# A change to a kernel

A Trainium2 kernel in Tile. Each change is traced through the code before it is run; then its result is given, and at the end why.

## The inputs

From the reference program:

~~~python
D_MODEL = 1024
BATCH = 1
SEQ = 256
DEPTH = 1
DEC_BATCH = 1
DEC_SEQ = 256
PAST_LEN = 128
GRID_W = 64
N_MEM = 256
MLSTM_HEADS = 4
MLSTM_DH = D_MODEL // 8
MLSTM_W = MLSTM_HEADS * MLSTM_DH
MLSTM_CHUNK = 128
ATTN_DH = 128
ATTN_HEADS = D_MODEL // ATTN_DH
KV_HEADS = 2
ATTN_GROUP = ATTN_HEADS // KV_HEADS
ATTN_W = ATTN_HEADS * ATTN_DH
Q_BLOCK = 128
ROPE_AXIS_DIM = ATTN_DH // 2
ROPE_THETA = 10000.0
MEM_HEADS = 4
MEM_DH = 128
MEM_W = MEM_HEADS * MEM_DH
N_BRANCH = 3
D_FF = ((8 * D_MODEL // 3 + 127) // 128) * 128
CONV_W = 3
DEEPNORM_ALPHA = (2.0 * DEPTH) ** 0.25
DEEPNORM_BETA = (8.0 * DEPTH) ** -0.25
LN_EPS = 1e-5
IN_SPLITS = (MLSTM_W, MLSTM_W, MLSTM_W, MLSTM_W, 4 * MLSTM_HEADS,
             ATTN_W, KV_HEADS * ATTN_DH, KV_HEADS * ATTN_DH, MEM_W, N_BRANCH * D_MODEL)
IN_W = sum(IN_SPLITS)
kernel_name = "hybrid_mlstm_gqa_mem_encoder"
~~~

The reference program's inputs, by name, type and shape:

~~~text
x_prompt: float32 [1, 256, 1024]
x_sample: float32 [1, 256, 1024]
mem_prompt: float32 [1, 256, 1024]
mem_sample: float32 [1, 256, 1024]
ln_in_g: float32 [1024]
ln_in_b: float32 [1024]
w_in: float32 [1, 1024, 7184]
mlstm_gate_bias: float32 [1, 16]
mlstm_conv_w: float32 [1, 3, 1024]
mlstm_conv_b: float32 [1, 1024]
mlstm_norm_g: float32 [1, 512]
attn_q_norm_g: float32 [1, 128]
attn_k_norm_g: float32 [1, 128]
w_mem_kv: float32 [1, 1024, 1024]
w_branch_mlstm: float32 [1, 512, 1024]
w_branch_attn: float32 [1, 1024, 1024]
w_branch_mem: float32 [1, 512, 1024]
w_out: float32 [1, 1024, 1024]
ln1_g: float32 [1, 1024]
ln1_b: float32 [1, 1024]
w_ffn_up: float32 [1, 1024, 5632]
ffn_conv_w: float32 [1, 3, 5632]
ffn_conv_b: float32 [1, 5632]
w_ffn_down: float32 [1, 2816, 1024]
ln2_g: float32 [1, 1024]
ln2_b: float32 [1, 1024]
~~~

## The kernel

This version passes the check below. Parts that the changes do not touch are left out, as marked.

~~~python
import math
from collections import deque
from contextlib import ExitStack
import numpy as np
import concourse.bass as bass
import concourse.tile as tile
from concourse import mybir
from concourse.masks import make_identity
from concourse._compat import with_exitstack
F32 = mybir.dt.float32
F32R = mybir.dt.float32r
AF = mybir.ActivationFunctionType
ALU = mybir.AluOpType
AX = mybir.AxisListType
P = 128
D = 1024
KT = D // P
T = 256
NT = 512
NTT = NT // P
HM = 4
# ... lines 22 to 24 left out
DFF = 2816
NF = DFF // P
EPS = 1e-5
ALPHA = 2.0 ** 0.25
SCALE = DH ** -0.5
# ... lines 30 to 43 stand in the diff
        self.pd = pool("pd", 4, space=bass.MemoryType.PSUM)
        self.pa = pool("pa", 4, space=bass.MemoryType.PSUM)
        self.dram = pool("dram", 1, space=bass.MemoryType.DRAM)
        self.jobs = []
        self.side = deque()
    def a(self, name, dtype=F32):
        return self.acts.tile([P, 512], dtype, tag="a", name=name)
    def ps(self, name, dense=False):
        if dense:
            return self.pd.tile([P, 512], F32, tag="pd", name=name)
        return self.pa.tile([P, 512], F32, tag="pa", name=name)
    def sm(self, shape, tag, bufs=2):
        return self.small.tile(shape, F32, tag=tag, name=tag, bufs=bufs)
    def split(self, src, name, scale=None):
        nc = self.nc
        hi, lo = self.a(f"{name}h", F32R), self.a(f"{name}l", F32R)
        n = src.free_size()
        h, l = hi[:, :n], lo[:, :n]
        if scale is None:
            nc.scalar.copy(h, src)
            nc.vector.tensor_tensor(l, src, h.bitcast(F32), op=ALU.subtract)
        else:
            nc.scalar.activation(h, src, AF.Copy, scale=scale)
            nc.vector.scalar_tensor_tensor(
# ... lines 68 to 74 stand in the diff
        nc.sync.dma_start(
            raw[:, :n].rearrange("p (k c) -> p k c", k=nk),
            w[k0 * P : (k0 + nk) * P, c0 : c0 + ncol].rearrange("(k p) c -> p k c", p=P),
# ... lines 78 to 85 stand in the diff
            out, in_, self.mhalf.to_broadcast(list(in_.shape)), op=ALU.pow
        )
    def mm3(self, ps, lh, ll, rh, rl, first, last):
        mm = self.nc.tensor.matmul
        mm(ps, lh, rh, start=first, stop=False)
        mm(ps, lh, rl, start=False, stop=False)
        mm(ps, ll, rh, start=False, stop=last)
    def stat(self, chunk, sub, x, evac, name, k0=0):
        def run():
            wh, wl = chunk()
            ps = self.ps(name, dense=True)
            nk = wh.shape[1]
            c = slice(sub * P, sub * P + P)
            for k in range(nk):
                xh, xl = x[k0 + k]
                self.mm3(ps, wh[:, k, c], wl[:, k, c], xh, xl, k == 0, k == nk - 1)
# ... lines 102 to 129 stand in the diff
                    ts = slice(t * P, t * P + P)
                    for kk in range(2):
                        k = 2 * c + kk
                        xh, xl = x[k]
                        mm = self.nc.tensor.matmul
                        o = box[t][:, :ncol]
                        mm(o, xh[:, ts], wh[:, kk, :], start=(k == 0), stop=False)
                        mm(o, xh[:, ts], wl[:, kk, :], start=False, stop=False)
# ... lines 138 to 146 stand in the diff
    def add_flush(self):
        self.jobs.append((None, self.flush))
    def run_jobs(self):
# ... lines 150 to 165 stand in the diff
        make_identity(nc, self.ident)
        self.anti = cst.tile([P, P], F32, name="anti")
        nc.gpsimd.memset(self.anti, 0.0)
        nc.gpsimd.affine_select(
# ... lines 170 to 177 stand in the diff
        for sgn in (1, -1):
            m = cst.tile([P, P], F32, name=f"mask{sgn}")
            nc.gpsimd.memset(m, 0.0)
            nc.gpsimd.affine_select(
# ... lines 182 to 184 left out
            self.mask.append(m)
    def late_constants(self):
        nc, io, cst = self.nc, self.io, self.cst
        rows = self.a("rows")[:56, :].rearrange("p (j c) -> p j c", j=4)
        nc.vector.memset(rows, 0.0)
        for j in range(3):
            nc.sync.dma_start(rows[0:44, j, :], io["ffn_conv_w"][0, j].rearrange("(f p) -> f p", p=P))
            nc.sync.dma_start(rows[44:52, j, :], io["mlstm_conv_w"][0, j].rearrange("(f p) -> f p", p=P))
        nc.sync.dma_start(rows[0:44, 3, :], io["ffn_conv_b"][0].rearrange("(f p) -> f p", p=P))
        nc.sync.dma_start(rows[44:52, 3, :], io["mlstm_conv_b"][0].rearrange("(f p) -> f p", p=P))
        nc.sync.dma_start(rows[52:56, 0, :], io["mlstm_norm_g"][0].rearrange("(f p) -> f p", p=P))
        ps = self.ps("colp")
# ... lines 197 to 207 left out
        for which, nm in (("q", "attn_q_norm_g"), ("k", "attn_k_norm_g")):
# ... lines 209 to 219 left out
    def gains(self, g, b):
        out = []
        for v in (g, b):
            v = v[0] if len(v.shape) == 2 else v
            t = [self.a("gain") for _ in range(2)]
            for h in range(2):
                self.nc.sync.dma_start(t[h], v[h * 512 : h * 512 + 512].partition_broadcast(P))
            out.append(t)
        return out
    def layer_norm(self, y, gb):
        nc = self.nc
        st = self.sm([P, 2, 6], "lnst")
        for h in range(2):
            nc.vector.bn_stats(st[:, h, :], y[h])
        mv = self.sm([P, 2], "lnmv")
        nc.vector.bn_aggr(mv, st.rearrange("p a b -> p (a b)"))
        r = self.sm([P, 2], "lnr")
        nc.vector.tensor_scalar(r[:, 0:1], mv[:, 1:2], EPS, None, op0=ALU.add)
        self.rsqrt(r[:, 1:2], r[:, 0:1])
        for h in range(2):
            nc.vector.scalar_tensor_tensor(
                y[h], y[h], mv[:, 0:1], gb[0][h], op0=ALU.subtract, op1=ALU.mult
            )
            nc.vector.scalar_tensor_tensor(
                y[h], y[h], r[:, 1:2], gb[1][h], op0=ALU.mult, op1=ALU.add
            )
    def transposed(self, rows, name):
        out = []
        for f in range(KT):
            ps = self.ps(f"{name}p{f}")
            for t in range(NTT):
                nc_in = rows[t][f // 4][:, (f % 4) * P : (f % 4) * P + P]
# ... lines 252 to 270 stand in the diff
        q, prob, probT, o = {}, {}, {}, {}
        def scores(h, g):
            ps = self.ps(f"sc{h}{g}")
            kh, kl = kparts(h)
            qh, ql = q[h]
            ks = slice(g * T, g * T + T)
            for qt in range(2):
                qs = slice(g * T + qt * P, g * T + qt * P + P)
                self.mm3(ps[:, qt * T : qt * T + T], qh[:, qs], ql[:, qs], kh[:, ks], kl[:, ks], True, True)
            s3 = ps.rearrange("p (a b) -> p a b", a=2)
            nm = self.sm([P, 2], "nmax", 4)
            nc.vector.tensor_reduce(nm, s3, axis=AX.X, op=ALU.max, negate=True)
            p = self.a("prob")
            rs = self.sm([P, 2], "rsum", 4)
            for qt in range(2):
                nc.scalar.activation(
                    p[:, qt * T : qt * T + T], s3[:, qt, :], AF.Exp,
# ... lines 288 to 316 left out
        steps = []
        n = len(units)
        for i in range(-1, n + 2):
            def f(i=i):
                if i + 1 < n and units[i + 1][1] == 0:
                    q[units[i + 1][0]] = qparts(units[i + 1][0])
                if i >= 2:
                    values(*units[i - 2])
                if 0 <= i - 1 < n:
                    turn(*units[i - 1])
                if 0 <= i < n:
                    scores(*units[i])
# ... lines 329 to 331 left out
        def f(i, ps):
            nc = self.nc
            w = [self.col[:, j, 44 + i : 45 + i] for j in range(4)]
            y = self.a("mcv")
            self.conv(y, ps, w)
            th = self.a("mth")
            nc.scalar.activation(th, y, AF.Tanh, scale=0.5)
            o = self.a(f"mqk{i}")
            nc.vector.scalar_tensor_tensor(o, th, 1.0, y, op0=ALU.add, op1=ALU.mult)
            out[i] = o
        return f
    def conv(self, y, ps, w):
        nc = self.nc
        nc.scalar.activation(y, ps, AF.Identity, bias=w[3], scale=w[1])
        y3 = y.rearrange("p (g t) -> p g t", g=2)
        p3 = ps.rearrange("p (g t) -> p g t", g=2)
# ... lines 348 to 353 left out
    def mlstm_inputs(self):
        nc = self.nc
        self.vx = []
        for t in range(NTT):
            v = self.vpool.tile([P, HM, DH + 1], F32, name=f"vx{t}")
            nc.gpsimd.memset(v[:, :, DH : DH + 1], 1.0)
            self.vx.append(v)
        self.oT = {}
        self.gates = {}
    def ev_vog(self, b):
        def f(t, ps):
            nc = self.nc
            vx = self.vx[t]
            if b == 0:
                nc.scalar.copy(vx[:, 0:3, 0:DH], ps[:, 0:384].rearrange("p (h d) -> p h d", h=3))
                return
            if b == 1:
                nc.scalar.copy(vx[:, 3, 0:DH], ps[:, 0:P])
                self.oT[t] = self.a(f"oT{t}")
# ... lines 373 to 380 stand in the diff
                    ps[:, 312 + 8 * d : 320 + 8 * d].rearrange("p (y h) -> p y h", y=2),
                    self.gbias[:, 8 * d : 8 * d + 8].rearrange("p (y h) -> p y h", y=2),
                    op=ALU.add,
                )
            self.gates[t] = g
        return f
    def mlstm_steps(self, qk, hT):
        nc = self.nc
# ... lines 389 to 410 stand in the diff
            nc.vector.scalar_tensor_tensor(lf, fp, 0.0, e, op0=ALU.min, op1=ALU.subtract)
            bl, c, cm = tile8("m_bl"), tile8("m_c"), tile8("m_cm")
            nc.vector.tensor_tensor_scan(bl, keep, lf, 0.0, op0=ALU.mult, op1=ALU.add)
            nc.vector.tensor_tensor(c, li, bl, op=ALU.subtract)
            nc.vector.tensor_tensor_scan(cm, drop, c, 0.0, op0=ALU.add, op1=ALU.max)
            v4 = lambda t: t.rearrange("p (g c i) -> p g c i", g=2, c=2)
            blv, cv, cmv = v4(bl), v4(c), v4(cm)
            cx = self.cst.tile([8, 2], F32, name="m_cx")
            mp = self.cst.tile([8, 2], F32, name="m_mp")
            nc.vector.tensor_scalar(cx, cmv[:, :, 0, P - 1], 0.0, None, op0=ALU.max)
            nc.vector.tensor_tensor(mp, blv[:, :, 0, P - 1], cx, op=ALU.add)
            M = tile8("m_M")
            Mv = v4(M)
            nc.vector.tensor_scalar(Mv[:, :, 0, :], cmv[:, :, 0, :], 0.0, None, op0=ALU.max)
            wt = tile8("m_wt")
# ... lines 426 to 433 left out
            fl, nM = tile8("m_fl"), e
            nc.vector.tensor_tensor(fl, bl, M, op=ALU.add)
            nc.scalar.activation(fl, fl, AF.Exp, scale=-1.0)
            nc.vector.tensor_scalar(nM, M, -1.0, None, op0=ALU.mult)
            ps = self.ps("colsT")
            for i, q in enumerate((c, wt, fl, nM)):
                for ch in range(4):
                    j = i * 4 + ch
                    nc.tensor.transpose(ps[:, j * 8 : j * 8 + 8], q[:, ch * P : ch * P + P], self.ident[:8, :8])
            cols = self.cst.tile([P, 4, 4, 8], F32, name="m_cols")
            nc.scalar.copy(cols.rearrange("p a b c -> p (a b c)"), ps[:, 0:128])
            ps2 = self.ps("colsB")
            flip = self.cst.tile([P, 16, 4], F32, name="m_flip")
            nc.vector.tensor_copy(flip, cols.rearrange("p a b c -> p (a b) c")[:, :, 4:8])
            nc.tensor.matmul(ps2[:, 0:64], self.anti, flip.rearrange("p a b -> p (a b)"), start=True, stop=True)
# ... lines 449 to 459 stand in the diff
                ps = self.ps(f"kn{t}")
                for h in range(HM):
                    nc.tensor.transpose(ps[:, h * P : h * P + P], qk[4 + h][:, t * P : t * P + P], self.ident)
                kw = self.a("kw")
                w = colq(1, d, t)
                for h in range(HM):
                    nc.vector.tensor_scalar(
                        kw[:, h * P : h * P + P], ps[:, h * P : h * P + P], w[:, h : h + 1], SCALE * 0.25,
                        op0=ALU.mult, op1=ALU.mult,
                    )
                C = self.vpool.tile([P, HM, DH + 1], F32, tag="C", name=f"C{g}{d}", bufs=2)
                for hp in range(2):
# ... lines 472 to 478 left out
                    nc.scalar.copy(
                        C[:, 2 * hp : 2 * hp + 2, :], pc[:, 0:258].rearrange("p (h d) -> p h d", h=2)
                    )
                S["C", g, d] = C
# ... lines 483 to 507 stand in the diff
                ps = self.ps(f"st{t}")
                for h in range(HM):
                    nc.tensor.matmul(
                        ps[:, h * P : h * P + P], qk[4 + h][:, t * P : t * P + P], qk[h][:, t * P : t * P + P],
                        start=True, stop=True,
                    )
                for d in range(2):
                    p = S["p", t, d]
                    nc.vector.scalar_tensor_tensor(p, ps, SCALE * 0.25, p, op0=ALU.mult, op1=ALU.mult)
            return f
        def out(t, h):
            g, c = t // 2, t % 2
            ds = 0 if c == 1 else 1
            def f():
# ... lines 522 to 542 left out
                hs = S["h", t][:, h * P : h * P + P]
# ... lines 544 to 548 left out
        def norm(t):
            def f():
                hm = S["h", t]
                mv = self.sm([P, HM, 2], "hmv")
                for h in range(HM):
                    st = self.sm([P, 6], "hst", 4)
                    nc.vector.bn_stats(st, hm[:, h * P : h * P + P])
                    nc.vector.bn_aggr(mv[:, h, :], st)
                r = self.sm([P, HM], "hr")
                nc.vector.tensor_scalar(r, mv[:, :, 1], EPS, None, op0=ALU.add)
                self.rsqrt(r, r)
                for h in range(HM):
                    nc.vector.tensor_scalar(
                        hm[:, h * P : h * P + P], hm[:, h * P : h * P + P], mv[:, h, 0:1], r[:, h : h + 1],
                        op0=ALU.subtract, op1=ALU.mult,
                    )
                nc.vector.scalar_tensor_tensor(hm, self.oT[t], 1.0, hm, op0=ALU.add, op1=ALU.mult)
            return f
        def turn(h):
            def f():
                ps = self.ps(f"hmT{h}")
                for t in range(NTT):
                    nc.tensor.transpose(
                        ps[:, t * P : t * P + P], S["h", t][:, h * P : h * P + P], self.ident
# ... lines 573 to 584 stand in the diff
        def f(t, ps):
            nc = self.nc
            x = self.a("rx")
            nc.scalar.copy(x, ps)
            for col, nh, which, sink, (mul, add) in parts:
                n = nh * P
                xs = x[:, col : col + n]
                if which is None:
                    sink(t, xs)
                    continue
                def step(xs=xs, n=n, nh=nh, which=which, sink=sink, mul=mul, add=add):
                    x3 = xs.rearrange("p (h d) -> p h d", h=nh)
                    t1 = self.a("rt1")
                    t2 = self.a("rt2")
                    nc.scalar.activation(t1[:, :n], xs, AF.Square)
# ... lines 600 to 610 left out
                    for s in range(2):
                        pick = lambda z, s: z.rearrange("p (h x s d) -> p h x s d", h=nh, x=2, s=2)[:, :, :, s, :]
                        tbs = tb[:, 1, :].rearrange("p (x s d) -> p x s d", x=2, s=2)[:, :, s, :]
                        nc.vector.tensor_tensor(
                            pick(t2[:, :n], s), pick(xs, 1 - s),
                            tbs.unsqueeze(1).to_broadcast([P, nh, 2, 32]), op=ALU.mult,
                        )
                    nc.vector.tensor_tensor(t1[:, :n], t1[:, :n], t2[:, :n], op=ALU.add)
                    for h in range(nh):
                        nc.vector.tensor_scalar(
                            t2[:, h * P : h * P + P], t1[:, h * P : h * P + P], ss[:, h : h + 1], None, op0=ALU.mult
                        )
                    sink(t, t2)
                self.side.append(step)
        return f
    def build(self):
# ... lines 627 to 660 stand in the diff
        def cross():
            self.side.extend(
                self.attend(
                    range(HC), lambda h: qcT.pop(h), lambda h: kcT[h],
                    lambda h, g, kt: [z[:, h * P : h * P + P] for z in vc[2 * g + kt]], hcT,
                )
            )
        self.add(cross)
# ... lines 669 to 679 left out
        def v_sink(t, r):
            if t % 2 == 0:
                va[t // 2] = [self.a(f"va{t // 2}", F32R) for _ in range(2)]
            hi, lo = [z[:, (t % 2) * T : (t % 2) * T + T] for z in va[t // 2]]
# ... lines 684 to 710 left out
            def f(i, ps):
                s = sig[i]
                if first:
                    merged[i] = self.a(f"mg{i}")
                    nc.vector.scalar_tensor_tensor(merged[i], s, 1.0, ps, op0=ALU.add, op1=ALU.mult)
                    return
                nc.vector.scalar_tensor_tensor(s, s, 1.0, ps, op0=ALU.add, op1=ALU.mult)
                nc.vector.tensor_tensor(merged[i], merged[i], s, op=ALU.add)
                if last:
                    merged[i] = self.split(merged[i], f"mgs{i}")
            return f
        def branch(n, w, hT, nk, first, last, name):
            a, b = [], []
            keep, self.jobs = self.jobs, a
            self.add_stat(w_in, C_G + n * D, KT, xT, ev_gate, f"g{name}")
            self.jobs = b
            self.add_stat(w, 0, KT, [LazyPair(hT, i) for i in range(nk)], ev_branch(first, last), f"b{name}")
            self.jobs = keep
            for p, q in zip(a, b):
                self.jobs += [p, q]
        branch(2, io["w_branch_mem"][0], hcT, HC, True, False, "c")
        qk = {}
        self.add(self.mlstm_inputs)
        self.add_stat(w_in, C_QK, 8, xT, self.ev_conv_silu(qk), "qk")
        for b, (c0, n) in enumerate(((C_V, 384), (C_V + 384, 328), (C_V + 712, 328))):
            self.add_nat(w_in, c0, n, xT, self.ev_vog(b), f"vog{b}")
        self.add_flush()
        self.add(lambda: self.side.extend(self.mlstm_steps(qk, hmT)))
        branch(1, io["w_branch_attn"][0], haT, HA, False, False, "a")
# ... lines 740 to 746 stand in the diff
        def load_y():
            for t in range(NTT):
                y[t] = []
                for h in range(2):
                    r = self.a(f"y{t}{h}")
                    nc.sync.dma_start(r, xd[t, h])
                    y[t].append(r)
            y["gb"] = self.gains(io["ln1_g"], io["ln1_b"])
        def residual(t, h, ps):
            nc.vector.scalar_tensor_tensor(y[t][h], y[t][h], ALPHA, ps, op0=ALU.mult, op1=ALU.add)
# ... lines 757 to 773 stand in the diff
                    mm(ps, xh[:, ts], wl[:, k % 2, :], start=False, stop=False)
# ... lines 775 to 782 stand in the diff
            def ev(i, ps):
                w = [self.col[:, j, which * NF + f : which * NF + f + 1] for j in range(4)]
                u = self.a("up")
                self.conv(u, ps, w)
                if which == 0:
                    nc.scalar.activation(u, u, AF.Gelu_apprx_tanh)
                    up[f] = u
                    return
                hf[f] = self.a(f"hf{f}")
# ... lines 792 to 798 stand in the diff
        acc = {}
        hs = {}
# ... lines 801 to 806 stand in the diff
            mm = nc.tensor.matmul
            mm(o, xh[:, ts], wh[:, 0, cs], start=(f == 0), stop=False)
            mm(o, xh[:, ts], wl[:, 0, cs], start=False, stop=False)
            mm(o, xl[:, ts], wh[:, 0, cs], start=False, stop=(f == NF - 1))
        dn = [self.chunk(w_dn, f, 1, 0, D) for f in range(NF)]
        def down(f):
            def run():
                if f == 0:
# ... lines 815 to 833 stand in the diff
                        down_mm(f, t, half, *parts[f])
                for half in range(2):
                    residual(t, half, acc[t, half])
                self.layer_norm(y[t], gb2)
                dst = io["out"][t // 2]
                for half in range(2):
                    nc.sync.dma_start(
# ... lines 841 to 850 stand in the diff
    def __iter__(self):
        return iter(self.d[self.i])
class LazyItem(LazyPair):
    pass
@with_exitstack
def encoder(ctx: ExitStack, tc: tile.TileContext, io):
    Encoder(ctx, tc, io).build()
_INS = [
    "x_prompt", "x_sample", "mem_prompt", "mem_sample", "ln_in_g", "ln_in_b", "w_in",
# ... lines 860 to 863 left out
def _rope_table():
    t = np.arange(T)
# ... lines 866 to 874 left out
def kernel(**inputs):
# ... lines 876 to 880 left out
    io = {
# ... lines 882 to 891 left out
~~~

## The check

Each version is built for the chip and then run in the instruction-level simulator with its race detector on. The run must end, and the outputs must be finite and agree with the reference within bounds. A version can fail by a data race, a semaphore race, a deadlock, NaN or inf, wrong values, a read of memory that it has not written, or a refusal by the build. The simulator fills memory that was never written with NaN and refuses most reads of bytes that still belong to an earlier tile. Tile gives a tile its slot at its first write; tiles of one tag take their slots in the order in which the code first writes them, while other ready work may be reordered; a deadlock over slots is found when the kernel is built. The race detector takes semaphore waits and drains, with what follows from them, as order. Queue order serves between TensorE's matmuls and transposes, except in the row-tile case below; on another engine it does not order a compute instruction's write after an earlier compute instruction's read, whatever the distance. It also counts as data races, when nothing orders them, two engines on one PSUM bank and 32-partition quadrant, reads included; two matmuls from different row tiles of one tiling mode into one bank and quadrant; and two Pool instructions in which different Q7 cores both read or both write the same 16 partitions, the cores being counted from each operand's start partition. A wait on an engine's compute instruction covers its earlier compute instructions. Most reads of SBUF or PSUM bytes last written under another tensor's name are refused, padding included.

## Change 1, to the kernel above

~~~diff
--- before.py
+++ after.py
@@ -30,14 +30,16 @@
 NEG = -1.0e30
 C_QK, C_V, C_QA, C_KV, C_QC, C_G = 0, 1024, 2064, 3088, 3600, 4112
 LOOKAHEAD = 3
-NA = 58
+NW = 6
+NA = 62
+EARLY = 2
 class Encoder:
     def __init__(self, ctx, tc, io):
         self.tc, self.nc, self.io = tc, tc.nc, io
         pool = lambda name, bufs, **kw: ctx.enter_context(tc.tile_pool(name=name, bufs=bufs, **kw))
         self.cst = pool("cst", 1)
-        self.wraw = pool("wraw", 4)
-        self.whl = pool("whl", 5)
+        self.wraw = pool("wraw", 3)
+        self.whl = pool("whl", NW)
         self.acts = pool("acts", NA)
         self.vpool = pool("vpool", 1)
         self.small = pool("small", 2)
@@ -68,7 +70,7 @@
                 l, src, scale, h.bitcast(F32), op0=ALU.mult, op1=ALU.subtract
             )
         return hi, lo
-    def prep(self, w, k0, nk, c0, ncol):
+    def prep(self, w, k0, nk, c0, ncol, pieces=1):
         nc = self.nc
         n = nk * ncol
         raw = self.wraw.tile([P, 1024], F32, tag="raw", name="raw")
@@ -78,8 +80,10 @@
         )
         hi = self.whl.tile([P, 1024], F32R, tag="hi", name="whi")
         lo = self.whl.tile([P, 1024], F32R, tag="lo", name="wlo")
-        nc.scalar.copy(hi[:, :n], raw[:, :n])
-        nc.vector.tensor_tensor(lo[:, :n], raw[:, :n], hi[:, :n].bitcast(F32), op=ALU.subtract)
+        for i in range(pieces):
+            s = slice(i * n // pieces, (i + 1) * n // pieces)
+            nc.scalar.copy(hi[:, s], raw[:, s])
+            nc.vector.tensor_tensor(lo[:, s], raw[:, s], hi[:, s].bitcast(F32), op=ALU.subtract)
         return [t[:, :n].rearrange("p (k c) -> p k c", k=nk) for t in (hi, lo)]
     def rsqrt(self, out, in_):
         self.nc.gpsimd.tensor_tensor(
@@ -102,28 +106,21 @@
             evac(ps)
         return run
     def chunk(self, *args):
-        box = []
-        def make():
-            if not box:
-                box.append(self.prep(*args))
-        def get():
-            make()
-            return box[0]
-        return make, get
+        return Chunk(self, args)
     def add_stat(self, w, c0, ntile, x, evac, name):
         nk = len(x)
         per = max(1, 1024 // (nk * P))
         for i in range(ntile):
             if i % per == 0:
-                make, get = self.chunk(w, 0, nk, c0 + i * P, per * P)
-            self.jobs.append((make, self.stat(get, i % per, x, lambda p, i=i: evac(i, p), f"{name}{i}")))
+                ch = self.chunk(w, 0, nk, c0 + i * P, per * P)
+            self.jobs.append(([ch], self.stat(ch.get, i % per, x, lambda p, i=i: evac(i, p), f"{name}{i}")))
     def add_nat(self, w, c0, ncol, x, evac, name):
         nk = len(x)
         box = {}
         for c in range(nk // 2):
-            make, get = self.chunk(w, 2 * c, 2, c0, ncol)
-            def run(c=c, get=get):
-                wh, wl = get()
+            ch = self.chunk(w, 2 * c, 2, c0, ncol)
+            def run(c=c, ch=ch):
+                wh, wl = ch.get()
                 for t in range(NTT):
                     if c == 0:
                         box[t] = self.ps(f"{name}{t}", dense=True)
@@ -138,9 +135,9 @@
                         mm(o, xl[:, ts], wh[:, kk, :], start=False, stop=(k == nk - 1))
                     if c == nk // 2 - 1:
                         evac(t, box[t])
-            self.jobs.append((make, run))
+            self.jobs.append(([ch], run))
     def add(self, fn):
-        self.jobs.append((lambda: None, fn))
+        self.jobs.append(([], fn))
     def flush(self):
         while self.side:
             self.side.popleft()()
@@ -150,16 +147,27 @@
         jobs = self.jobs
         nxt = 0
         flushes = [i for i, j in enumerate(jobs) if j[0] is None] + [len(jobs)]
-        for i, (make, run) in enumerate(jobs):
+        last = {}
+        for i, (chunks, _) in enumerate(jobs):
+            for c in chunks or ():
+                last[id(c)] = i
+        live = lambda i: sum(1 for c in made if last[id(c)] >= i)
+        made = []
+        for i, (chunks, run) in enumerate(jobs):
             while nxt < len(jobs) and nxt <= i + LOOKAHEAD:
-                if jobs[nxt][0] is not None:
-                    jobs[nxt][0]()
+                new = [c for c in jobs[nxt][0] or () if c not in made]
+                if nxt > i and live(i) + len(new) > NW:
+                    break
+                for c in new:
+                    c.get()
+                    made.append(c)
                 nxt += 1
             run()
             left = next(f for f in flushes if f >= i) - i
             for _ in range(-(-len(self.side) // max(1, left))):
                 if self.side:
                     self.side.popleft()()
+        self.jobs = []
     def constants(self):
         nc, io, cst = self.nc, self.io, self.cst
         self.ident = cst.tile([P, P], F32, name="ident")
@@ -170,8 +178,6 @@
             out=self.anti, in_=self.anti, compare_op=ALU.not_equal, fill=1.0,
             base=-(P - 1), pattern=[[1, P]], channel_multiplier=1,
         )
-        self.ones = cst.tile([P, P], F32, name="ones")
-        nc.vector.memset(self.ones, 1.0)
         self.mhalf = cst.tile([P, 1], F32, name="mhalf")
         nc.vector.memset(self.mhalf, -0.5)
         self.mask = []
@@ -252,19 +258,33 @@
                 self.nc.tensor.transpose(ps[:, t * P : t * P + P], nc_in, self.ident)
             out.append(self.split(ps, f"{name}{f}"))
         return out
-    def load_rows(self, a, b, name):
-        rows = []
-        for t in range(NTT):
-            src = (a if t < 2 else b)[0]
-            r = []
-            for h in range(2):
-                x = self.a(f"{name}{t}{h}")
-                self.nc.sync.dma_start(
-                    x, src[(t % 2) * P : (t % 2) * P + P, h * 512 : h * 512 + 512]
-                )
-                r.append(x)
-            rows.append(r)
-        return rows
+    def load_row(self, pair, t, name):
+        r = []
+        for h in range(2):
+            x = self.a(f"{name}{t}{h}")
+            self.nc.sync.dma_start(
+                x, pair[t // 2][0, (t % 2) * P : (t % 2) * P + P, h * 512 : h * 512 + 512]
+            )
+            r.append(x)
+        return r
+    def turn_part(self, rows, ts, out, name):
+        nc = self.nc
+        n = len(ts) * P
+        per = 512 // n
+        cs = slice(ts[0] * P, ts[0] * P + n)
+        for f0 in range(0, KT, per):
+            ps = self.ps(f"{name}p{f0}")
+            for j in range(per):
+                f = f0 + j
+                for i, t in enumerate(ts):
+                    src = rows[t][f // 4][:, (f % 4) * P : (f % 4) * P + P]
+                    nc.tensor.transpose(ps[:, j * n + i * P : j * n + i * P + P], src, self.ident)
+            for j in range(per):
+                if f0 + j not in out:
+                    out[f0 + j] = (self.a(f"{name}{f0 + j}h", F32R), self.a(f"{name}{f0 + j}l", F32R))
+                hi, lo = [z[:, cs] for z in out[f0 + j]]
+                nc.scalar.copy(hi, ps[:, j * n : j * n + n])
+                nc.vector.tensor_tensor(lo, ps[:, j * n : j * n + n], hi.bitcast(F32), op=ALU.subtract)
     def attend(self, heads, qparts, kparts, v, hT):
         nc = self.nc
         units = [(h, g) for h in heads for g in range(2)]
@@ -373,8 +393,10 @@
                 nc.scalar.activation(self.oT[t][:, 0:200], ps[:, P:328], AF.Tanh, scale=0.5)
                 return
             nc.scalar.activation(self.oT[t][:, 200:512], ps[:, 0:312], AF.Tanh, scale=0.5)
-            g = self.cst.tile([P, 2, 2, 8], F32, name=f"gate{t}")
-            nc.gpsimd.memset(g, 0.0)
+            if t == 0:
+                self.gt = self.a("gates")
+                nc.gpsimd.memset(self.gt, 0.0)
+            g = self.gt[:, t * P : t * P + P].rearrange("p (d y h) -> p d y h", d=2, y=2)
             for d in range(2):
                 nc.vector.tensor_tensor(
                     g[:, d, :, 4 * d : 4 * d + 4],
@@ -389,22 +411,22 @@
         steps = []
         S = {}
         def rows():
-            r = []
-            for y in range(2):
-                ps = self.ps(f"rows{y}")
-                for g in range(2):
-                    for c in range(2):
-                        o = ps[0:8, (2 * g + c) * P : (2 * g + c + 1) * P]
-                        nc.tensor.matmul(o, self.gates[2 * g + c][:, 0, y, :], self.ident, start=True, stop=False)
-                        nc.tensor.matmul(o, self.gates[2 * g + 1 - c][:, 1, y, :], self.anti, start=False, stop=True)
-                r.append(ps[0:8, :])
-            li, fp = r
+            ps = self.ps("rows")
+            for g in range(2):
+                for c in range(2):
+                    o = ps[0:64, (2 * g + c) * P : (2 * g + c + 1) * P]
+                    fwd = self.gates[2 * g + c][:, 0].rearrange("p y h -> p (y h)")
+                    bwd = self.gates[2 * g + 1 - c][:, 1].rearrange("p y h -> p (y h)")
+                    nc.tensor.matmul(o, fwd, self.ident, start=True, stop=False)
+                    nc.tensor.matmul(o, bwd, self.anti, start=False, stop=True)
+            li = ps[0:8, :]
             tile8 = lambda n: self.a(n)[0:8, :]
             keep, drop = tile8("m_keep"), tile8("m_drop")
             for z, bulk, head in ((keep, 1.0, 0.0), (drop, 0.0, NEG)):
                 nc.gpsimd.memset(z, bulk)
                 nc.gpsimd.memset(z.rearrange("p (a b) -> p a b", a=4)[:, :, 0:1], head)
-            e, lf = tile8("m_e"), tile8("m_lf")
+            fp, e, lf = tile8("m_fp"), tile8("m_e"), tile8("m_lf")
+            nc.scalar.copy(fp, ps[32:40, :])
             nc.scalar.activation(e, fp, AF.Abs)
             nc.scalar.activation(e, e, AF.Exp, scale=-1.0)
             nc.scalar.activation(e, e, AF.Ln, bias=1.0)
@@ -449,11 +471,29 @@
             bcols = self.cst.tile([P, 4, 4, 4], F32, name="m_bcols")
             nc.scalar.copy(bcols.rearrange("p a b c -> p (a b c)"), ps2[:, 0:64])
             S["cols"], S["bcols"] = cols, bcols
+            nat = self.cst.tile([P, 4, 2, 4], F32, name="m_nat")
+            for t in range(NTT):
+                for d in range(2):
+                    nc.gpsimd.tensor_copy(nat[:, t, d, :], colq(3, d, t))
+            S["nat"] = nat
         def colq(q, d, t):
             if d == 0:
                 return S["cols"][:, q, t, 0:4]
             return S["bcols"][:, q, t ^ 1, :]
-        steps.append(rows)
+        def spread():
+            ps = self.ps("natT")
+            nc.tensor.transpose(ps[0:32, 0:P], S["nat"].rearrange("p a b c -> p (a b c)"), self.ident)
+            r = self.cst.tile([32, P], F32, name="m_natT")
+            nc.scalar.copy(r, ps[0:32, 0:P])
+            md = self.dram.tile([NTT, 2, 512], F32, name="md")
+            nc.sync.dma_start(md.rearrange("a b (h c) -> (a b h) c", h=HM), r)
+            S["md"] = md
+            load(0)
+        def load(t):
+            for d in range(2):
+                p = S["p", t, d] = self.a("pw")
+                nc.sync.dma_start(p, S["md"][t, d].partition_broadcast(P))
+        steps += [rows, spread]
         def state(g, d):
             t = 2 * g + d
             def f():
@@ -483,25 +523,16 @@
             return f
         def weights(t, d):
             def f():
-                dg = self.a("diag")
-                nm = colq(3, d, t)
-                for h in range(HM):
-                    nc.vector.tensor_scalar(
-                        dg[:, h * P : h * P + P], self.ident, nm[:, h : h + 1], None, op0=ALU.mult
-                    )
-                ps = self.ps(f"mb{t}{d}")
-                nc.tensor.matmul(ps, self.ones, dg, start=True, stop=True)
-                p = self.a("pw")
-                nc.vector.tensor_tensor(
-                    p.rearrange("p (h t) -> p h t", h=HM), ps.rearrange("p (h t) -> p h t", h=HM),
-                    self.mask[d].unsqueeze(1).to_broadcast([P, HM, P]), op=ALU.add,
+                p = S["p", t, d]
+                p3 = p.rearrange("p (h t) -> p h t", h=HM)
+                nc.gpsimd.tensor_tensor(
+                    p3, p3, self.mask[d].unsqueeze(1).to_broadcast([P, HM, P]), op=ALU.add
                 )
                 cc = colq(0, d, t)
                 for h in range(HM):
                     nc.scalar.activation(
                         p[:, h * P : h * P + P], p[:, h * P : h * P + P], AF.Exp, bias=cc[:, h : h + 1]
                     )
-                S["p", t, d] = p
             return f
         def qkt(t):
             def f():
@@ -573,12 +604,17 @@
                     )
                 hT[h] = self.split(ps, f"hm{h}", scale=self.ng[:, h : h + 1])
             return f
-        for g in range(2):
-            steps += [state(g, 0), state(g, 1)]
-            for t in (2 * g, 2 * g + 1):
+        steps += [state(0, d) for d in range(2)]
+        for t in range(NTT + 1):
+            if t < NTT:
                 steps += [weights(t, 0), weights(t, 1), qkt(t)]
-                steps += [out(t, h) for h in range(HM)]
-                steps.append(norm(t))
+                if t + 1 < NTT:
+                    steps.append(lambda t=t: load(t + 1))
+            if t > 0:
+                steps += [out(t - 1, h) for h in range(HM)]
+                steps.append(norm(t - 1))
+            if t == 2:
+                steps += [state(1, d) for d in range(2)]
         steps += [turn(h) for h in range(HM)]
         return steps
     def ev_rope(self, parts, eps_scale):
@@ -627,34 +663,73 @@
         nc, io = self.nc, self.io
         w_in, w_kv = io["w_in"][0], io["w_mem_kv"][0]
         self.constants()
-        mem = self.load_rows(io["mem_prompt"], io["mem_sample"], "mem")
-        first = [self.chunk(w_kv, 0, KT, i * P, P) for i in range(2)]
-        x = self.load_rows(io["x_prompt"], io["x_sample"], "x")
-        gb = self.gains(io["ln_in_g"], io["ln_in_b"])
-        memT = self.transposed(mem, "mT")
+        mems = (io["mem_prompt"], io["mem_sample"])
+        mem, memT, vchunk, vps = {}, {}, [], {}
+        def v_chunk():
+            vchunk.append(self.prep(w_kv, 2 * len(vchunk), 2, 512, 512, 2))
+        def v_part(t, cs):
+            if t not in vps:
+                vps[t] = self.ps(f"vc{t}", dense=True)
+            ts = slice(t * P, t * P + P)
+            for k in [2 * c + kk for c in cs for kk in range(2)]:
+                (xh, xl), (wh, wl) = memT[k], [z[:, k % 2, :] for z in vchunk[k // 2]]
+                mm = nc.tensor.matmul
+                mm(vps[t], xh[:, ts], wh, start=(k == 0), stop=False)
+                mm(vps[t], xh[:, ts], wl, start=False, stop=False)
+                mm(vps[t], xl[:, ts], wh, start=False, stop=(k == KT - 1))
+            if cs[-1] == 3:
+                vc[t] = self.split(vps[t], f"vc{t}")
         kcT, vc = {}, {}
+        mem[0] = self.load_row(mems, 0, "mem")
+        v_chunk()
+        self.turn_part(mem, [0], memT, "mT0")
+        v_chunk()
+        mem[1] = self.load_row(mems, 1, "mem")
+        v_part(0, [0])
+        v_part(0, [1])
+        v_chunk()
+        self.turn_part(mem, [1], memT, "mT1")
+        v_part(1, [0, 1])
+        v_chunk()
+        mem[2] = self.load_row(mems, 2, "mem")
+        v_part(0, [2, 3])
+        v_part(1, [2, 3])
+        mem[3] = self.load_row(mems, 3, "mem")
+        self.turn_part(mem, [2], memT, "mT2")
+        v_part(2, [0, 1, 2, 3])
+        self.turn_part(mem, [3], memT, "mT3")
+        v_part(3, [0, 1, 2, 3])
+        mem.clear()
+        memT = [memT[k] for k in range(KT)]
         def ev_split(out, name, scale=None):
             def f(i, ps):
                 out[i] = self.split(ps, f"{name}{i}", scale)
             return f
-        xT = []
+        xs = (io["x_prompt"], io["x_sample"])
+        x, xT = {}, {}
         xd = self.dram.tile([NTT, 2, P, 512], F32, name="xd")
         def x_norm(t):
-            def f():
-                self.layer_norm(x[t], gb)
-                for h in range(2):
-                    nc.sync.dma_start(xd[t, h], x[t][h])
-            return f
+            self.layer_norm(x[t], gb)
+            for h in range(2):
+                nc.sync.dma_start(xd[t, h], x[t][h])
         self.add_stat(w_kv, 0, HC, memT, ev_split(kcT, "kcT"), "kc")
-        self.add_nat(w_kv, 512, 512, memT, ev_split(vc, "vc"), "vc")
-        self.side.extend(x_norm(t) for t in range(NTT))
+        for i, ((ch,), _) in enumerate(self.jobs[:3]):
+            ch.get()
+            x[i] = self.load_row(xs, i, "x")
+            if i == 0:
+                gb = self.gains(io["ln_in_g"], io["ln_in_b"])
+        x[3] = self.load_row(xs, 3, "x")
+        norms = [(0,), (1, 2), (3,), ()]
+        for i, (_, run) in enumerate(self.jobs):
+            for t in norms[i]:
+                x_norm(t)
+            if i == 3:
+                self.turn_part(x, range(NTT), xT, "xT")
+            run()
+        self.jobs = []
+        x.clear()
+        xT = [xT[k] for k in range(KT)]
         self.side.append(self.late_constants)
-        def x_turn():
-            xT.extend(self.transposed(x, "xT"))
-        self.side.append(x_turn)
-        self.add_flush()
-        self.run_jobs()
-        self.jobs = []
         qcT = {}
         hcT, haT, hmT = {}, {}, {}
         self.add_stat(w_in, C_QC, HC, xT, ev_split(qcT, "qcT", SCALE), "qc")
@@ -740,7 +815,6 @@
         self.add_flush()
         branch(0, io["w_branch_mlstm"][0], hmT, HM, False, True, "m")
         self.run_jobs()
-        self.jobs = []
         w_out = io["w_out"][0]
         mT = [merged[i] for i in range(KT)]
         y = {}
@@ -757,17 +831,14 @@
         self.add(load_y)
         self.add_nat(w_out, 0, 512, mT, lambda t, ps: residual(t, 0, ps), "o0")
         half = [self.chunk(w_out, 2 * c, 2, 512, 512) for c in range(4)]
-        for c in range(4):
-            self.jobs.append((half[c][0], (lambda: None) if c < 3 else None))
         w_up = io["w_ffn_up"][0]
-        x2T = []
-        def second_half():
-            parts = [g() for _, g in half]
-            for t in range(NTT):
+        x2T = {}
+        def second_half(t):
+            def f():
                 ps = self.ps(f"o1{t}", dense=True)
                 ts = slice(t * P, t * P + P)
                 for k in range(KT):
-                    wh, wl = parts[k // 2]
+                    wh, wl = half[k // 2].get()
                     xh, xl = mT[k]
                     mm = nc.tensor.matmul
                     mm(ps, xh[:, ts], wh[:, k % 2, :], start=(k == 0), stop=False)
@@ -775,8 +846,11 @@
                     mm(ps, xl[:, ts], wh[:, k % 2, :], start=False, stop=(k == KT - 1))
                 residual(t, 1, ps)
                 self.layer_norm(y[t], y["gb"])
-            x2T.extend(self.transposed([y[t] for t in range(NTT)], "x2T"))
-        self.jobs[-1] = (half[3][0], second_half)
+                if t == 2:
+                    self.turn_part(y, [0, 1], x2T, "x2T")
+            return f
+        for c in range(4):
+            self.jobs.append((half, second_half(c)))
         hf = {}
         up = {}
         def ev_up(f, which):
@@ -792,7 +866,28 @@
                 nc.vector.tensor_tensor(hf[f], up[f], u, op=ALU.mult)
             return ev
         xs = [LazyItem(x2T, k) for k in range(KT)]
-        for f in range(NF):
+        early = [(f, which) for f in range(EARLY) for which in range(2)]
+        eps = {}
+        for g in range(2):
+            for f, which in early:
+                if g == 0:
+                    eps[f, which, "w"] = self.chunk(w_up, 0, KT, which * DFF + f * P, P)
+                ch = eps[f, which, "w"]
+                def run(g=g, f=f, which=which, ch=ch):
+                    if g == 0:
+                        eps[f, which] = self.ps(f"ue{f}{which}", dense=True)
+                    elif (f, which) == early[0]:
+                        self.turn_part(y, [2, 3], x2T, "x2T")
+                    ps = eps[f, which]
+                    wh, wl = ch.get()
+                    gs = slice(g * T, g * T + T)
+                    for k in range(KT):
+                        xh, xl = x2T[k]
+                        self.mm3(ps[:, gs], wh[:, k], wl[:, k], xh[:, gs], xl[:, gs], k == 0, k == KT - 1)
+                    if g == 1:
+                        ev_up(f, which)(0, ps)
+                self.jobs.append(([ch], run))
+        for f in range(EARLY, NF):
             self.add_stat(w_up, f * P, 1, xs, ev_up(f, 0), f"ua{f}")
             self.add_stat(w_up, DFF + f * P, 1, xs, ev_up(f, 1), f"ub{f}")
         w_dn = io["w_ffn_down"][0]
@@ -801,6 +896,8 @@
         z = {}
         TAIL = 4
         def down_mm(f, t, half, wh, wl):
+            if f not in hs:
+                hs[f] = self.split(hf[f], f"hs{f}")
             xh, xl = hs[f]
             ts, cs = slice(t * P, t * P + P), slice(half * 512, half * 512 + 512)
             o = acc[t, half]
@@ -815,19 +912,14 @@
                     for t in range(NTT):
                         for half in range(2):
                             acc[t, half] = self.ps(f"dn{t}{half}", dense=(t >= 2))
-                wh, wl = dn[f][1]()
+                wh, wl = dn[f].get()
                 for t in range(NTT):
                     for half in range(2):
                         down_mm(f, t, half, wh, wl)
             return run
-        def down_prep(f):
-            def make():
-                dn[f][0]()
-                hs[f] = self.split(hf[f], f"hs{f}")
-            return make
         def tail():
             gb2 = self.gains(io["ln2_g"], io["ln2_b"])
-            parts = {f: dn[f][1]() for f in range(NF - TAIL, NF)}
+            parts = {f: dn[f].get() for f in range(NF - TAIL, NF)}
             for t in range(NTT):
                 for half in range(2):
                     for f in range(NF - TAIL, NF):
@@ -841,10 +933,16 @@
                         dst[0, (t % 2) * P : (t % 2) * P + P, half * 512 : half * 512 + 512], y[t][half]
                     )
         for f in range(NF - TAIL):
-            self.jobs.append((down_prep(f), down(f)))
-        for f in range(NF - TAIL, NF):
-            self.jobs.append((down_prep(f), tail if f == NF - 1 else (lambda: None)))
+            self.jobs.append(([dn[f]], down(f)))
+        self.jobs.append((dn[NF - TAIL :], tail))
         self.run_jobs()
+class Chunk:
+    def __init__(self, enc, args):
+        self.enc, self.args, self.parts = enc, args, None
+    def get(self):
+        if self.parts is None:
+            self.parts = self.enc.prep(*self.args)
+        return self.parts
 class LazyPair:
     def __init__(self, d, i):
         self.d, self.i = d, i
~~~

### Trace

1. Inventory in diff order.
   - Constants: NW=6, NA 58 to 62, EARLY=2; wraw 4 to 3 and whl 5 to 6 buffers.
   - `prep` splits its copies into `pieces`. `Chunk` replaces the make/get pairs.
   - `run_jobs` gates lookahead by live chunks and resets `self.jobs`.
   - `self.ones` is removed. `load_row` and `turn_part` are added.
   - Gates move from cst into one acts tile with 32-wide h. `rows` makes one PSUM tile of 64 rows and copies fp out.
   - `m_nat`, `m_natT` and DRAM `md` appear. `pw` is loaded by broadcast DMA, and the mask add goes to Pool. The step order changes.
   - `build` has a hand-written start, a per-t second half, early up-projections in two halves, lazy `hs`, and a single tail job.

2. Space. acts holds 62 x 2 KiB = 124, whl 6 x 2 x 4 = 48, wraw 12, together 184 KiB against 172 before. vpool holds six tiles of 2064 bytes, about 12.1 KiB. The cst tiles include ident, anti and the masks (2 KiB), col, `m_cols`, `m_flip`, `m_bcols`, `m_nat` and `m_natT` (about 2.5 KiB with col); rope tables and others are left out. About 12 KiB of the 208 remain for these, so an overflow is not shown. The total cannot be formed.

3. `prep` with pieces=2 and n=1024 covers 0:512 and 512:1024. With pieces=1 the slice is 0:n. Every returned byte is written.

4. Can whl deadlock under `run_jobs`? A chunk is made ahead only if `live(i) + len(new) <= NW`. In the output projection, at o0 c=1 three are live, plus four half chunks makes 7, so it breaks. At c=2, 2+4=6 is allowed. At second_half(1) there are 4+1 and at (2) 4+2. At (3) a seventh is refused, since `last` of the half chunks is that very job. After it the half chunks drop out. At the down phase, f=15 gives 3+4 and breaks; f=16 gives 2+4=6. When nxt==i nothing was made ahead beyond shared chunks, so the forced make fits. Every non-live chunk has all its readers earlier in code. `live` names `made` before its assignment, but is called only after it.

5. Flush jobs carry None, and `jobs[nxt][0] or ()` and `chunks or ()` handle them. `flushes` still finds them.

6. The start. Four `v_chunk` calls precede three kc chunks; the seventh prep needs vchunk 0 released, and its last reader, `v_part(3, ...)`, is earlier. `turn_part` for ts=[0] has n=128, per=4, f0=0 and 4, and writes columns 0:128 of all eight hi/lo pairs. `v_part(0,[0])` reads `xh[:, 0:128]` of k=0,1 only: written. `v_part(0,[2,3])` comes after all four chunks exist. Each vps tile is its own bank of the four in pd, so the open accumulation groups do not clear one another's bits, which the Trainium skill's PSUM page ties to bank and quadrant. k==0 starts, k==7 stops, then the split. `memT` is rebound to a list only after the last `v_part`.

7. x path. `self.jobs[:3]` unpacks one chunk each; x[0..2] load, then x[3]. Norms run t=0, then 1 and 2, then 3. At i==3 first `x_norm` has nothing to do, then `turn_part(x, range(4), xT)` with n=512, per=1. All rows are normalized. acts then: memT 16, vc 8, kcT 6, x 8, xT 16 = 54 of 62. `late_constants` goes first into side, before the rope steps queued later. It is popped after the first qc job.

8. Gates. `self.gt[:, t*128:...]` as d=2, y=2 gives h=32; the memset at t==0 covers all 512 columns before any add. `[:, 0]` merged is 64 columns, so `ps[0:64]` matches M=64. Row y*32+h puts li at 0:8 and fp at 32:40. start=True fwd, then bwd accumulates into the same columns before the next start clears bits: finished columns keep their data. fp is copied by ScalarE to partitions 0:8, so `scalar_tensor_tensor(lf, fp, 0.0, e...)` has both SBUF inputs in quadrant 0. `c = li - bl` has one PSUM input.

9. `nat` is [P, 4, 2, 4], and the loops write all 32 columns from `colq(3, d, t)`. The cols and bcols are written above by ScalarE, and Pool touches only SBUF. The transpose gives row t*8+d*4+h with 128 values. `md.rearrange("a b (h c) -> (a b h) c")` has 32 rows of 128: it matches. `md[t, d]` broadcast gives p[:, h*128+j] = nM of j and head h, the value the ones-times-diagonal product gave. The DRAM read after write is on a tracked pool tile.

10. Does anything still read `self.ones`? No printed line does; lines 197 to 219 and 522 to 542 are left out, so this stays open but unsupported.

11. Step order. load(0) is in `spread`; weights(0); load(1); weights(1), qkt(1), load(2), out(0), norm(0). Each `S["p", t, d]` exists before weights(t). C has two buffers: state(1,*) is appended in the t==2 trip after out(1), the last reader of group 0; out(2) is in the t==3 trip. The order holds.

12. Slot pressure in acts. During branch a: xT 16, haT 16, merged 8, qk 8, oT 4, gates 1 = 53. In `rows` the live m tiles peak at about 7 with fp, giving 60. The same count on the old code gives 52+6=58, exactly the old NA. In the middle trip t=2, after load(3): pw for t=1,2,3 is 6, gates gone and oT[0] gone after norm(0), 51+6, one h tile, one sig = 59. Temporaries in `out` stand in left-out lines; three slots remain. At out(1)'s end p1 frees, so kw in state(1) fits. Tight, but no cycle is shown.

13. Second half. residual(t,1) and layer norm per t; at t==2 `turn_part(y,[0,1])`, n=256, per=2, writes columns 0:256. Early g=0 reads just those. `turn_part(y,[2,3])` runs at the first g=1 job, after second_half(3), writing 256:512. The four `ue` banks fill pd until g=1; between them no other dense tile is written. start=True for g=1 clears bits in the bank, not the finished data in columns 0:256. Nothing accumulates there again. `ev_up` runs which=0 before which=1 for each f.

14. Down. `hs[f]` is split at first use, after hf[f]; acc uses four pa and four pd banks. The tail gets f=18..21 with stop at NF-1. acts there is small.

15. Pool mask add: p and mask are in SBUF, all starting at partition 0, so the Q7 cores match. Exp on ScalarE follows under Tile's waits.

16. Weighing. Layouts, accumulation flags and chunk liveness close. What remains is possible, not shown: acts slots in the mLSTM phase, the SBUF total, and an unseen use of `ones`. The riskiest new access is the broadcast read of `md`, closed by the sync DMA of all 32 rows in `spread` before `load(0)`. The forecast is a pass.

Verdict before the run: it passes the check (chance of passing: 77 in 100).

### Result

The version passed the check.

## Why change 1 passed

A near version deadlocked:

~~~text
DeadlockException: Deadlock detected!
Tile C10_3674 (needed by I-3678, InstTensorCopy from kernel.py::510) is waiting for a slot of tag 'C' of pool 'vpool' (bufs=2); all of that tag's slots are held by C00_3603, C01_3655.
Tile st0_3745 (needed by I-3746, InstMatmult from kernel.py::532) is waiting for a slot of tag 'pa' of pool 'pa' (bufs=4); all of that tag's slots are held by C100_3675, C101_3679, C110_3694, C111_3698.
Tile ga4_4159 (needed by I-4160, InstMatmult from kernel.py::93) is waiting for a slot of tag 'pd' of pool 'pd' (bufs=4); all of that tag's slots are held by ba2_3961, ba3_4100, ga2_3887, ga3_4022.
[cut]
~~~

From that version to this one (the hunks that bear on the fault; 20 others are left out):

~~~diff
--- before.py
+++ after.py
@@ -596,11 +605,15 @@
                 hT[h] = self.split(ps, f"hm{h}", scale=self.ng[:, h : h + 1])
             return f
-        steps += [state(g, d) for g in range(2) for d in range(2)]
+        steps += [state(0, d) for d in range(2)]
         for t in range(NTT + 1):
             if t < NTT:
                 steps += [weights(t, 0), weights(t, 1), qkt(t)]
+                if t + 1 < NTT:
+                    steps.append(lambda t=t: load(t + 1))
             if t > 0:
                 steps += [out(t - 1, h) for h in range(HM)]
                 steps.append(norm(t - 1))
+            if t == 2:
+                steps += [state(1, d) for d in range(2)]
         steps += [turn(h) for h in range(HM)]
         return steps
~~~

The easiest place to break is tag `C`, with `bufs=2`. Each `state(g, d)` writes one C tile, and `out(t, h)` for the same g is the likely reader (part of its body is left out). The near version ran `[state(g, d) for g in range(2) for d in range(2)]` before any `out`.

Its message shows `C10_3674` waiting while `C00_3603` and `C01_3655` hold both slots. All four `pa` banks are held by C100, C101, C110 and C111, evidently the group 1 PSUM products waiting to be copied into C tiles. `st0_3745`, the `qkt(0)` tile, therefore gets no bank. Without it the t=0 outputs that should free a slot of group 0 cannot run, which closes the circle. The pd wait of ga4 is likely downstream; the message is cut.

This version appends only `state(0, d)` first, and appends `state(1, d)` under `if t == 2`, after `out(1, h)`. The kernel before the change was protected by `for g in range(2)`, which put both states of a group after the outputs of the group before it and ahead of that group's own `weights`, `qkt` and outputs.

The deciding rule, that tiles of a tag take slots in code order and a slot cycle is found at build, comes from the check's text and the message. Nothing reaches a chip. The near version also lacks the `load(t + 1)` steps and differs in 20 hunks that are not shown; `state` order alone was not run.

The trace in hindsight. The forecast was right. Step 11 decided it: two C buffers, and `state(1,*)` appended after out(1). It did not follow the other half of the circle, the four `pa` banks, and step 16 ranked the `md` read as riskiest instead. Step 12 is false in "peak at about 7 with fp": fp's last printed reader is the `lf` line, where keep, drop, fp, e and lf make 5; the printed peak, at `fl`, is 6 (c, bl, M, wt, fl, e) without fp. Step 12's count for `out` and step 10 on `ones` rested on left-out lines. The pass settles the SBUF total, the acts slots and `ones`, which nothing built still reads.

To carry over. When steps that each take a rotating tile are reordered, count the tiles taken before the first reader that frees one, and check whether that reader needs a PSUM bank held by the producers waiting for the slot.
